# A change to a kernel

A Trainium2 kernel in Tile. Each change is traced through the code before it is run; then its result is given, and at the end why.

## The inputs

From the reference program:

~~~python
D_MODEL = 1024
BATCH = 1
SEQ = 512
DEPTH = 2
LRU_WIDTH = D_MODEL
LRU_BLOCKS = 8
LRU_BLOCK_W = LRU_WIDTH // LRU_BLOCKS
CONV_W = 4
LRU_C = 8.0
MLA_HEADS = 8
QK_NOPE = 128
QK_ROPE = 64
QK_HEAD = QK_NOPE + QK_ROPE
V_HEAD = D_MODEL // MLA_HEADS
Q_RANK = 256
KV_RANK = 128
ROPE_THETA = 10000.0
Q_BLOCK = 128
D_FF = -(-8 * D_MODEL // (3 * 256)) * 256
EPS = 1e-6
D_IN = LRU_WIDTH + Q_RANK + KV_RANK + QK_ROPE + 2 * D_MODEL
IN_SPLIT_POINTS = (LRU_WIDTH,
                   LRU_WIDTH + Q_RANK,
                   LRU_WIDTH + Q_RANK + KV_RANK,
                   LRU_WIDTH + Q_RANK + KV_RANK + QK_ROPE,
                   LRU_WIDTH + Q_RANK + KV_RANK + QK_ROPE + D_MODEL)
DEPTH_2 = 1
D_MIX = D_MODEL
MLSTM_WIDTH = D_MIX // 2
MLSTM_HEADS = 4
MLSTM_HEAD_DIM = MLSTM_WIDTH // MLSTM_HEADS
MLSTM_CHUNK = 64
CONV_WIDTH = 4
POOL_WIDTH = D_MIX - MLSTM_WIDTH
POOL_WINDOWS = (2, 4, 8, 16)
POOL_GROUPS = len(POOL_WINDOWS)
N_EXPERTS = 32
TOP_K = 4
def setup_inputs(seed=0):
    out = dict(first_inputs(seed))
    for name, value in second_inputs(seed + 1).items():
        if name != "x":
            out[name + "_2"] = value
    return out
def setup_inputs(seed=0):
    import zlib
    import numpy as np
    out = dict(_drawn_inputs(seed))
    spreads = {}
    factors = {'lru_ba': 8.0,
     'lru_bx': 4.388,
     'q_norm_g': 8.0,
     'kv_norm_g': 5.631,
     'ig_b_2': 64.0,
     'b_gate_2': 8.0,
     'b_up_2': 24.771,
     'b_down_2': 8.0,
     'head_norm_g_2': 2.855}
    for name, (base, spread) in spreads.items():
        noise = np.random.default_rng([zlib.crc32(name.encode()), seed]).standard_normal(out[name].shape)
        drawn = base * np.exp(spread * noise) if base else spread * noise
        out[name] = __import__('jax').numpy.asarray(drawn.astype(out[name].dtype))
    for name, factor in factors.items():
        out[name] = (out[name] * factor).astype(out[name].dtype)
    return out
~~~

## The kernel

This version passes the check below. Parts that the changes do not touch are left out, as marked.

~~~python
import numpy as _np
import concourse.bass as bass
import concourse.tile as tile
from concourse import mybir
from contextlib import ExitStack
F32 = mybir.dt.float32
F32R = mybir.dt.float32r
BF16 = mybir.dt.bfloat16
I32 = mybir.dt.int32
U32 = mybir.dt.uint32
AF = mybir.ActivationFunctionType
OP = mybir.AluOpType
# ... lines 13 to 15 left out
P = 128
T = 512
# ... lines 18 to 25 left out
HALF = (slice(0, T // 2), slice(T // 2, T))
# ... lines 27 to 35 left out
def _constants():
# ... lines 37 to 59 left out
    c[:, C_CAP:C_CAP + NE] = _np.array([sum(s) for s in SLOTS])[None, :]
    c[:, C_FEW:C_FEW + NE] = _np.array([sum(s) for s in FEW[0]])[None, :]
# ... lines 62 to 173 left out
class _Kernel:
# ... lines 175 to 196 left out
        self.nc.tensor.matmul(ps, l, r, start=first, stop=last)
# ... lines 198 to 201 left out
    def split(self, src, hi, lo):
        self.nc.scalar.activation(hi, src, AF.Copy)
        self.nc.vector.tensor_sub(lo, src, hi.bitcast(F32))
    def load(self, n):
        nc = self.nc
        while self.next < len(COLS) and len(self.ready) < n:
# ... lines 208 to 210 left out
            lo = self.st.tile([P, 1024], F32R, tag="wlo", name="wlo", bufs=3)
            raw = self.st.tile([P, 1024], F32, tag="raw", name="raw", bufs=self.nraw)
            nc.sync.dma_start(raw[:, :c], self.a["ws"][self.off[i]:self.off[i] + P * c].rearrange("(p c) -> p c", p=P))
            self.split(raw[:, :c], hi[:, :c], lo[:, :c])
            self.ready.append((hi, lo))
    def stream(self):
        self.load(3)
        if self.aside:
            self.aside.pop(0)()
        return self.ready.pop(0)
    def pair_steps(self, rhs, ps):
        ps += [self.acc(), self.acc()]
        n = len(rhs)
        for k0 in range(0, n, 4):
            hi, lo = self.stream()
            for k in range(k0, min(k0 + 4, n)):
                for m in range(2):
                    c = ((k - k0) * 2 + m) * P
                    self.lin(ps[m], (hi[:, c:c + P], lo[:, c:c + P]), rhs[k], k == 0, k == n - 1)
            yield
    def pair_mm(self, rhs):
        ps = []
        for _ in self.pair_steps(rhs, ps):
# ... lines 234 to 239 left out
    def pair_halves(self, rhs, after=None):
        n = len(rhs)
        w = self.take((n + 3) // 4)
        ps = [self.acc(), self.acc()]
        for z in range(2):
# ... lines 245 to 247 left out
            for k, r in enumerate(rhs):
                hi, lo = w[k // 4]
                for m in range(2):
                    c = (k % 4 * 2 + m) * P
                    self.lin(ps[m][:, s], (hi[:, c:c + P], lo[:, c:c + P]), (r[0][:, s], r[1][:, s]), k == 0, k == n - 1)
# ... lines 253 to 255 left out
    def rsqrt(self, src, n, eps, w):
        nc = self.nc
        v = self.sm(w, "rv%d" % w)
        nc.vector.tensor_scalar(v, src, 1.0 / n, eps, op0=OP.mult, op1=OP.add)
        return self.rsqrt_of(v, w)
    def rsqrt_of(self, v, w):
# ... lines 262 to 267 left out
        for _ in range(3):
# ... lines 269 to 282 left out
    def colsum(self, tiles, n=4):
        ps = self.aux()
# ... lines 285 to 289 left out
    def bcast(self, col, n=4, ps=None):
# ... lines 291 to 294 left out
        if ps is None:
# ... lines 296 to 298 left out
    def square_into(self, s, src, first, scale=1.0):
        nc = self.nc
        if first:
            nc.scalar.activation(s, src, AF.Square, scale=scale)
        else:
            q = self.tmp.tile([P, T], F32, tag="sq", name="sq", bufs=2)[:, :src.shape[1]]
            nc.scalar.activation(q, src, AF.Square, scale=scale)
# ... lines 306 to 430 left out
    def lead(self, h):
        nc, tc = self.nc, self.tc
        qs = self.aux()
        for k in range(KD):
            q = self.t()
            nc.scalar.activation(q, self.X[k], AF.Square)
            for j in range(4):
                w = slice(j * P, (j + 1) * P)
                self.mm(qs[:, w], q[:, w], self.ones, j == 0 and k == 0, j == 3 and k == KD - 1)
        rb = self.bcast(self.inv_rms(qs.rearrange("p (j q) -> p j q", j=4)[:, :, 0], 4))
        ps = [self.acc(), self.acc(), self.acc(), self.pts(), self.pts(), self.pts()]
        with tc.tile_pool(name="ada0", bufs=1, reuse_waits="tile", side="right") as pool:
            for k in range(KD):
# ... lines 444 to 450 left out
                self.norm_tile(0, 0, 1, k, rb, slice(0, T))
                for m in range(6):
                    hi, lo = w[m // 2]
                    c = (k % 4 * 2 + m % 2) * P
                    self.lin(ps[m], (hi[:, c:c + P], lo[:, c:c + P]), h[k], k == 0, k == KD - 1)
# ... lines 456 to 479 left out
    def pair(self, pool, shape, tag, bufs=1):
# ... lines 481 to 491 left out
    def mixer(self, l, h, ps):
        nc, tc = self.nc, self.tc
        with ExitStack() as c:
# ... lines 495 to 507 left out
            def norm_q(x):
                self.norm_small([r for r, _ in x], [q for _, q in x], 256,
# ... lines 510 to 526 left out
            def gated(c):
                for f in (2 * c, 2 * c + 1):
                    nc.vector.scalar_tensor_tensor(YA[f], sga.pop(f), 1.0, YA[f], op0=OP.add, op1=OP.mult)
# ... lines 530 to 540 left out
            def attend(f):
                po = self.attend(pa, heads[f // 2], f % 2, sc.pop(f))
                av[f] = self.t()
                nc.vector.scalar_tensor_tensor(av[f], sgb.pop(f), 1.0, po, op0=OP.add, op1=OP.mult)
# ... lines 545 to 550 left out
            steps = {"x": lru_in, "q": lambda n: norm_q([squares(p) for p in (self.pair_mm(h) if l else ps[4:])]),
# ... lines 552 to 554 left out
                     "y": lambda f: nc.gpsimd.tensor_add(YA[f], YA[f], av.pop(f))}
# ... lines 556 to 561 left out
            if l == 0:
                while self.aside:
                    self.aside.pop(0)()
# ... lines 565 to 580 left out
    def residual(self, m, ps, g, s=slice(0, T)):
        x = self.X[m][:, s]
        self.nc.vector.scalar_tensor_tensor(x, ps, g, x, op0=OP.mult, op1=OP.add)
    def square_x(self, m, s=slice(0, T)):
# ... lines 585 to 639 left out
    def proj_k(self, pool, hd, ckv):
        hd["w"] = wh, wl = self.stream()
        hd["k"] = []
        for i in range(2):
            ps = self.acc()
            c = slice(i * P, (i + 1) * P)
# ... lines 646 to 649 left out
    def proj_v(self, pool, hd, ckv):
        wh, wl = hd["w"]
        V = self.pair(pool, [P, 4, 256], "V")
        for jj in range(2):
            ps = self.acc()
            for j in range(2):
                s = slice((2 * jj + j) * P, (2 * jj + j + 1) * P)
# ... lines 657 to 661 left out
    def scores(self, pool, hd, i, kr):
        nc = self.nc
        pt = [self.pts() for _ in range(3)]
        nc.vector.memset(pt[2][:, 256:384], 0.0)
        for b in range(4):
            n = (b + 1) * P
            nn = max(n, 256)
            qs = slice(b * P, (b + 1) * P)
# ... lines 670 to 686 left out
    def attend(self, pool, hd, i, pt):
# ... lines 688 to 694 left out
        for j in range(4):
            src, o, n = ((0, 0, 512), (1, 0, 384), (2, 0, 256), (2, 256, 256))[j]
            v = slice(i * P, (i + 1) * P)
            self.lin(po[:, T - n:], (V[0][:, j, v], V[1][:, j, v]),
                     (pts[src][0][:, o:o + n], pts[src][1][:, o:o + n]), j == 0, j == 3)
        return po
    def ffn(self, l, h, pool, fill, done):
        nc = self.nc
        for half in range(2):
# ... lines 704 to 712 left out
            for m in range(0, KD, 2):
                if l == 0 and half and m == KD - 2:
                    self.last_pair(acts, 0, 40, (1, 0, 1))
                    break
# ... lines 717 to 830 left out
    def second_mixer(self):
        nc, tc = self.nc, self.tc
        h = list(zip(self.hh, self.hl))
        with ExitStack() as c:
# ... lines 835 to 843 left out
            for kk in range(0, KD, 2):
                hi, lo = self.stream()
# ... lines 846 to 850 left out
                for i in range(2):
                    for j in range(4):
                        s = slice(j * P, (j + 1) * P)
                        self.lin(ps[j], (h[kk + i][0][:, s], h[kk + i][1][:, s]),
                                 (hi[:, 512 * i:512 * i + 512], lo[:, 512 * i:512 * i + 512]),
# ... lines 856 to 950 left out
    def head_scores(self, pool, hd, q, k, M, E, sel):
# ... lines 952 to 958 left out
        for j in range(4):
            n = T - j * P
            nn = max(n, 256)
            s = slice(j * P, (j + 1) * P)
# ... lines 963 to 976 left out
    def head_sums(self, pool, hd, V, M, E, sel):
# ... lines 978 to 983 left out
        v = slice(n_ * P, (n_ + 1) * P)
# ... lines 985 to 1054 left out
    def split_rows(self, out, src):
        nc, g = self.nc, slice(NE, 2 * NE)
        nc.scalar.activation(out, src, AF.Copy)
        nc.vector.tensor_sub(out[g], src[g], out[g].bitcast(F32))
# ... lines 1059 to 1068 left out
    def router_tiles(self, m):
# ... lines 1070 to 1075 left out
        for k in (m, m + 1):
            f, g = slice(k * P, (k + 1) * P), slice((k - m) * P, (k - m + 1) * P)
# ... lines 1078 to 1083 left out
        f = slice(m * P, (m + 2) * P)
# ... lines 1085 to 1099 left out
        for j in range(4):
            nc.vector.scalar_tensor_tensor(lg[:, j], lp[:, NE * j:NE * j + NE], r[:, j:j + 1], self.rows[:, 8:8 + NE],
                                           op0=OP.mult, op1=OP.add)
            nc.vector.max(m8[:, j], lg[:, j])
            nc.vector.max_index(i8[:, j], m8[:, j], lg[:, j])
        ix = keep([P, 4, 4], "ix")
        nc.vector.tensor_copy(ix, i8[:, :, 0:4])
        for j in range(4):
            nc.scalar.activation(self.XN[:, j], self.XN[:, j], AF.Copy, scale=r[:, j:j + 1])
            nc.scalar.dma_start(self.H2[j * P:(j + 1) * P, :], self.XN[:, j])
        eq = rt.tile([P, 16, NE], F32, tag="XT", name="eq", bufs=2)
        nc.vector.tensor_tensor(eq, ix.rearrange("p j k -> p (j k)")[:, :, None].to_broadcast([P, 16, NE]),
                                e32[:, None, :].to_broadcast([P, 16, NE]), op=OP.is_equal)
        sel = keep([P, 4, NE], "sel")
        nc.vector.reduce_sum(sel, eq.rearrange("p (j k) e -> p j e k", k=4), axis=AX.X)
        selb = keep([P, 4, 3, NE], "selb", BF16)
        nc.vector.tensor_copy(selb, sel[:, :, None, :].to_broadcast([P, 4, 3, NE]))
        pp = self.pts()
        for j in range(4):
            for i in range(j + 1):
                self.mm(pp[:, NE * j:NE * j + NE], self.trib if i == j else self.onesb, selb[:, i, 0], j == 0, False)
        for j in range(4):
            self.mm(pp[:, 4 * NE:5 * NE], self.onesb, selb[:, j, 0], False, j == 3)
        pc = self.pts()
        for j in range(4):
            self.mm(pc[0:96, 0:1], selb[:, j].rearrange("p a e -> p (a e)"), self.onesb[:, 0:1], j == 0, j == 3)
        g4 = keep([P, 4, 4], "g4")
        nc.vector.tensor_sub(g4, m8[:, :, 0:4], m8[:, :, 0:1].to_broadcast([P, 4, 4]))
        nc.scalar.activation(g4, g4, AF.Exp)
        self.pos = hold([P, 4, NE], "pos")
        nc.vector.scalar_tensor_tensor(self.pos, pp[:, 0:4 * NE].rearrange("p (j e) -> p j e", j=4), 1.0, sel, op0=OP.add,
                                       op1=OP.mult)
        nc.vector.tensor_scalar(self.pos, self.pos, -1.0, None, op0=OP.add)
        self.cc = hold([96, 1], "cc")
        nc.vector.tensor_copy(self.cc, pc[0:96, 0:1])
        self.krow = hold([P, NE], "krow")
        nc.vector.scalar_tensor_tensor(self.krow, pp[:, 4 * NE:5 * NE], 32.0, cst[:, C_KEY:C_KEY + NE], op0=OP.mult,
                                       op1=OP.subtract)
        gs = keep([P, 4], "gs")
        nc.vector.reduce_sum(gs, g4, axis=AX.X)
        nc.vector.tensor_scalar(gs, gs, 1.702, None, op0=OP.mult)
        nc.vector.reciprocal(gs, gs)
        nc.vector.tensor_mul(g4, g4, gs[:, :, None].to_broadcast([P, 4, 4]))
        nc.vector.tensor_mul(eq, eq, g4.rearrange("p j k -> p (j k)")[:, :, None].to_broadcast([P, 16, NE]))
        self.G = hold([P, 4, 3, NE], "G")
        nc.vector.reduce_sum(self.G[:, :, 0], eq.rearrange("p (j k) e -> p j e k", k=4), axis=AX.X)
        nc.gpsimd.tensor_copy(self.G[:, :, 1:3], self.G[:, :, 0:1].to_broadcast([P, 4, 2, NE]))
        self.gate0 = hold([P, 4, 6], "gate0", BF16)
        self.parts(self.gate0[:, :, 0:3], self.G[:, :, 0, 0], keep([P, 4], "gr0"))
        nc.gpsimd.tensor_copy(self.gate0[:, :, 3:6], self.tok)
    def parts(self, out, src, tmp):
        nc = self.nc
        for i in range(3):
            z = out[i] if isinstance(out, list) else out[..., i]
            nc.vector.tensor_copy(z, tmp if i else src)
            if i < 2:
                nc.vector.tensor_sub(tmp, tmp if i else src, z)
    def rank(self, tp):
# ... lines 1158 to 1164 stand in the diff
            nc.tensor.transpose(t0[0:NE, j * P:(j + 1) * P], self.pos[:, j], self.ident)
        pT = mo.tile([P, T], F32R, tag="g", name="pT", bufs=2)[0:NE]
        nc.scalar.activation(pT, t0[0:NE], AF.Copy)
        t1 = bank()
        for j in range(4):
            nc.tensor.transpose(t1[0:96, j * P:(j + 1) * P], self.G[:, j].rearrange("p a e -> p (a e)"), self.ident)
        self.gT = gT = mo.tile([P, T], F32R, tag="g", name="gT", bufs=2)[0:96]
        kc = keep([96, 1], "kc")
        nc.vector.scalar_tensor_tensor(kc, self.cc, 32.0, cst[0:96, C_KEYC:C_KEYC + 1], op0=OP.mult, op1=OP.subtract)
        cmp_ = keep([96, NE], "cmp")
        nc.vector.tensor_scalar(cmp_, self.krow[0:96], kc, None, op0=OP.is_gt)
        rk = keep([96, 1], "rk")
        nc.vector.reduce_sum(rk, cmp_, axis=AX.X)
        self.perm = hold([96, NE], "perm", F32R)
        nc.vector.tensor_scalar(self.perm, e32[0:96], rk, None, op0=OP.is_equal)
        pb = keep([NE, NE], "permb", BF16)
        nc.vector.tensor_copy(pb, self.perm[0:NE].bitcast(F32))
        t2 = bank()
        self.mm(t2[0:1, 0:NE], self.p32b[0:NE], pb, True, True)
        self.order = hold([1, NE], "order", I32)
        nc.vector.tensor_copy(self.order, t2[0:1, 0:NE])
        self.orderf = hold([1, NE], "orderf")
        nc.vector.tensor_copy(self.orderf, t2[0:1, 0:NE])
        self.split_rows(gT, t1[0:96])
        t3 = bank()
        for j in range(4):
            self.mm(t3[:, NE * j:NE * j + NE], pT[:, j * P:(j + 1) * P], self.perm[0:NE], j == 0, j == 3)
        self.posS = hold([P, 4, NE], "posS")
        nc.vector.tensor_copy(self.posS, t3[:, 0:4 * NE].rearrange("p (j e) -> p j e", j=4))
        self.posB = hold([P, 4, NE], "posB")
        nc.vector.tensor_scalar(self.posB, self.posS, -128.0, None, op0=OP.add)
        t4 = bank()
        for j in range(4):
            self.mm(t4[:, NE * j:NE * j + NE], gT[0:64, j * P:(j + 1) * P], self.perm[0:64], j == 0, j == 3)
        self.gates = hold([P, 4, NE, 6], "gates", BF16)
        nc.gpsimd.tensor_copy(self.gates[..., 3:6], self.tok[:, :, None, :].to_broadcast([P, 4, NE, 3]))
        self.parts(self.gates[..., 0:3], t4[:, 0:4 * NE].rearrange("p (j e) -> p j e", j=4),
                   mo.tile([P, 4, NE], F32, tag="bs", name="gr", bufs=4))
        cnt = mo.tile([NE, P], F32R, tag="bs", name="cnt", bufs=4)
        nc.gpsimd.tensor_copy(cnt, self.cc[0:NE].to_broadcast([NE, P]))
        t5 = bank()
        self.mm(t5[:, 0:NE], cnt, self.perm[0:NE], True, True)
        self.count = hold([P, NE], "count")
        nc.vector.tensor_copy(self.count, t5[:, 0:NE])
        over = keep([1, NE], "over")
        nc.vector.tensor_tensor(over, self.count[0:1], cst[0:1, C_FEW:C_FEW + NE], op=OP.is_gt)
        most = keep([1, 1], "most")
        nc.vector.reduce_max(most, over, axis=AX.X)
        self.many = hold([1, 1], "many", I32)
        nc.vector.tensor_copy(self.many, most)
    def down_bias_rows(self):
        nc, mo = self.nc, self.mo
        b = mo.tile([P, D], F32, tag="yy", name="bd", bufs=3)[0:96]
        for i in range(3):
            nc.scalar.dma_start(b[NE * i:NE * i + NE].rearrange("e (q c) -> e q c", q=4),
                                self.a["bias"][:, 2].rearrange("(e q) c -> e q c", q=4))
        self.bd = mo.tile([P, D], F32R, tag="yy", name="bdr", bufs=3)[0:96]
        nc.scalar.activation(self.bd, b, AF.Copy, scale=1.702)
        g = slice(2 * NE, 3 * NE)
        nc.vector.scalar_tensor_tensor(self.bd[g], b[g], 1.702, self.bd[g].bitcast(F32), op0=OP.mult, op1=OP.subtract)
    def down_bias(self, j):
# ... lines 1226 to 1232 stand in the diff
    def overflow_list(self):
        nc, cst, rp, mo = self.nc, self.cst, self.rp, self.mo
        e32, cap = cst[:, C_E32:C_E32 + NE], cst[:, C_CAP:C_CAP + NE]
        sh = [P, 16, NE]
        w = [self.slot() for _ in range(3)]
        nb, end, beg, ex, oe, zero = (w[0][:, 64 * i:64 * i + NE] for i in range(6))
        nc.vector.tensor_sub(ex, self.count, cap)
        nc.vector.tensor_scalar(nb, ex, 0.5, None, op0=OP.is_gt)
        for c in (128.5, 256.5, 384.5):
            nc.vector.scalar_tensor_tensor(nb, ex, c, nb, op0=OP.is_gt, op1=OP.add)
        nc.vector.memset(zero, 0.0)
        nc.vector.tensor_tensor_scan(end, nb, zero, initial=0.0, op0=OP.add, op1=OP.add)
        nc.vector.tensor_sub(beg, end, nb)
        self.nover = rp.tile([1, 1], I32, name="nover")
        nc.vector.tensor_copy(self.nover, end[0:1, NE - 1:NE])
        m, q = (x.rearrange("p (i e) -> p i e", e=NE) for x in w[1:])
        it = e32[:, 0:16, None].to_broadcast(sh)
        row = lambda x: x[:, None, :].to_broadcast(sh)
        nc.vector.tensor_tensor(m, it, row(beg), op=OP.is_ge)
        nc.vector.tensor_tensor(q, it, row(end), op=OP.is_lt)
        nc.vector.tensor_mul(m, m, q)
        self.orank = rp.tile([P, 16], F32, name="orank")
        nc.vector.tensor_mul(q, m, row(e32))
        nc.vector.reduce_sum(self.orank, q, axis=AX.X)
        self.obase = rp.tile([P, 16], F32, name="obase")
        nc.vector.tensor_sub(q, it, row(beg))
        nc.vector.scalar_tensor_tensor(q, q, 128.0, row(cap), op0=OP.mult, op1=OP.add)
        nc.vector.tensor_mul(q, q, m)
        nc.vector.reduce_sum(self.obase, q, axis=AX.X)
        nc.vector.tensor_mul(q[0:1], m[0:1], self.orderf[:, None, :].to_broadcast([1, 16, NE]))
        nc.vector.reduce_sum(oe[0:1, 0:16], q[0:1], axis=AX.X)
        self.oexp = rp.tile([1, 16], I32, name="oexpi")
        nc.vector.tensor_copy(self.oexp, oe[0:1, 0:16])
    def overflow(self):
        nc, tc, mo = self.nc, self.tc, self.mo
        SP = mybir.EngineType.SP
        e32 = self.cst[:, C_E32:C_E32 + NE]
        n = nc.values_load(self.nover[0:1, 0:1], min_val=0, max_val=16)
        with tc.For_i(0, n, 1) as it:
            w = lambda shape, name, dt=F32: mo.tile(shape, dt, name=name, tag=name)
            rk, ba, ei = w([P, 1], "o_rk"), w([P, 1], "o_ba"), w([1, 1], "o_ei", I32)
            nc.vector.tensor_copy(rk, self.orank[:, bass.ds(it, 1)])
            nc.vector.tensor_copy(ba, self.obase[:, bass.ds(it, 1)])
            nc.vector.tensor_copy(ei, self.oexp[:, bass.ds(it, 1)])
            e = nc.values_load(ei[0:1, 0:1], engines=(SP,), min_val=0, max_val=NE - 1)
            m = w([P, NE], "o_m")
            nc.vector.tensor_scalar(m, e32, rk, None, op0=OP.is_equal)
            q = w([P, 4, NE], "o_q")
            mb = m[:, None, :].to_broadcast([P, 4, NE])
            nc.vector.tensor_mul(q, self.posS, mb)
            pos = w([P, 4], "o_pos")
            nc.vector.reduce_sum(pos, q, axis=AX.X)
            nc.vector.tensor_scalar(pos, pos, ba, None, op0=OP.subtract)
            g = w([P, 4, 6], "o_gate", BF16)
            nc.vector.tensor_copy(g[:, :, 3:6], self.tok)
            part = w([P, 4], "o_part")
            for i in range(3):
                nc.vector.tensor_mul(q, self.gates[:, :, :, i], mb)
# ... lines 1291 to 1296 left out
            bs = mo.tile([96, P], BF16, tag="bs", name="bs", bufs=4)
# ... lines 1298 to 1309 left out
            self.catch_up()
# ... lines 1311 to 1316 left out
                                    pos[:, :, None, None].to_broadcast([P, 4, 2, n]), op=OP.is_equal)
        else:
            b["oh"] = b["oh"][:, :, 0:n]
            nc.vector.tensor_tensor(b["oh"], cst[:, None, C_IO:C_IO + n].to_broadcast([P, 4, n]),
                                    pos[:, :, None].to_broadcast([P, 4, n]), op=OP.is_equal)
        return b
    def find(self, b, gate):
        nc, cst, mo = self.nc, self.cst, self.mo
        rows, n = b["n"], P if b["twin"] else b["n"]
        ip = self.tps()
        for j in range(4):
            self.mm(ip[0:n, 0:6], b["oh"][:, j], gate(j), j == 0, j == 3)
        s = self.sm(6, "ips")
        nc.scalar.activation(s[0:n], ip[0:n, 0:6], AF.Copy)
        q = self.sm(1, "iq")
        nc.vector.tensor_scalar(q[0:n], s[0:n, 5:6], cst[0:n, C_NPAD:C_NPAD + 1], cst[0:n, C_PAD:C_PAD + 1], op0=OP.mult,
                                op1=OP.add)
        b["idx"] = self.small.tile([P, 1], I32, tag="idx", name="idx", bufs=6)
        nc.vector.scalar_tensor_tensor(b["idx"][0:n], s[0:n, 3:4], s[0:n, 4:5], q[0:n], op0=OP.add, op1=OP.add)
        self.ng += 1
        b["x"] = x = self.xgs[:, self.ng % XG]
        nc.gpsimd.indirect_dma_start(out=x[0:rows], out_offset=None, in_=self.H2[:, :],
                                     in_offset=bass.IndirectOffsetOnAxis(ap=b["idx"][0:rows, 0:1], axis=0),
                                     bounds_check=T - 1, oob_is_err=False)
        b["g"] = self.small.tile([P, 1], F32, tag="gsl", name="gsl", bufs=6)
        nc.vector.scalar_tensor_tensor(b["g"][0:n], s[0:n, 0:1], s[0:n, 1:2], s[0:n, 2:3], op0=OP.add, op1=OP.add)
    def fetch(self, b):
        nc, mo, n = self.nc, self.mo, b["n"]
        turned = lambda tp, k, i: nc.tensor.transpose(tp[:, i * n:(i + 1) * n], b["x"][0:n, k * P:(k + 1) * P],
                                                      self.ident[0:n, 0:n])
        def small():
            tp = self.tps()
            for k in range(KD):
                turned(tp, k, k)
            if b["twin"]:
                b["xt"] = xt = mo.tile([P, KD, n], F32, tag="xf", name="xf", bufs=2)
                nc.scalar.activation(xt.rearrange("p k s -> p (k s)"), tp, AF.Copy)
            else:
                b["xt"] = xt = mo.tile([P, KD, P], F32R, tag="xn", name="xn", bufs=1)
                self.split(tp.rearrange("p (k s) -> p k s", k=KD), xt[:, :, 0:n], xt[:, :, n:P])
        def part(c):
            if c == 0:
                self.nx += 1
                b["xt"] = [x[:, self.nx % 2] for x in self.xts]
            tp = self.tps()
            for k in range(4):
                turned(tp, 4 * c + k, k)
            self.split(tp, *(x[:, 512 * c:512 * c + 512] for x in b["xt"]))
        return [small] if n == 64 else [lambda: part(0), lambda: part(1)]
    def rings(self, z):
        nraw, nw = (NRAW - RAW0, AHEAD + 1 - EARLY) if z else (RAW0, EARLY)
        self.raws += list(self.wp[z].tile([P, nraw, 2048], F32, name="raw").rearrange("p n c -> n p c"))
        self.ws += list(self.wp[z].tile([P, nw, 2, 1024], F32R, name="w").rearrange("p n h c -> n p h c"))
    def tps(self):
        return self.ps2.tile([P, T], F32, tag="tps", name="tps", bufs=2)
    def chunks(self, e, whole=False):
        return [[(self.wrow("wgu", e, 4 * n + c), whole) for c in range(4)] for n in range(2)] + [
            (self.wrow("wd", e, c), whole) for c in ((0, 2, 1, 3) if whole else range(4))]
    def queue(self, srcs):
# ... lines 1376 to 1386 stand in the diff
                nc.sync.dma_start(self.raw, src)
            raw = self.raw[:, 1024 * i:1024 * i + 1024]
            if whole:
                self.halves.append((raw, None))
                continue
            w = self.ws[self.nsplit % (AHEAD + 1)]
            self.nsplit += 1
# ... lines 1394 to 1401 stand in the diff
            self.later.pop(0)()
    def product(self, p, b, x, k, w, first, last):
        n, (hi, lo) = b["n"], w
        if n == 64:
            if first:
                self.mm(p, x[:, k], hi, True, False)
            self.mm(p[0:n], x[:, k, 0:n], lo, False, False)
            if not first:
                self.mm(p, x[:, k], hi, False, last)
        else:
            s = slice(k * P, (k + 1) * P)
            self.lin(p, (x[0][:, s], x[1][:, s]), (hi, lo), first, last)
    def gate_up(self, n, bsel, blocks, among=()):
        nc, mo = self.nc, self.mo
# ... lines 1416 to 1422 stand in the diff
                k = 2 * c + i
                for p, b in zip(ps, blocks):
                    for s in range(2):
                        w = slice(s * T, (s + 1) * T)
                        self.product(p[s], b, b["xt"], k, [x if x is None else x[:, w] for x in wt], k == 0, k == KD - 1)
                        if k == 0:
                            o = s * D + n * T
                            self.mm(p[s][0:b["n"]], bsel[:, 0:b["n"]], self.bias[:, o:o + T], False, False)
                self.step(among, k)
        for p, b in zip(ps, blocks):
            b["u%d" % n] = self.slot()[0:b["n"]]
            self.later += self.gated(p, b["n"], b["u%d" % n])
    def step(self, among, k):
# ... lines 1436 to 1442 stand in the diff
                r = p[64 - 64 * s:128 - 64 * s]
                self.mm(r, b["xt"][:, k], w[:, s * T:(s + 1) * T], k == 0, k == KD - 1)
            if k == 0:
                for s in range(2):
                    o = s * D + n * T
                    self.mm(p[64 - 64 * s:128 - 64 * s], bsel[:, 0:64], self.bias[:, o:o + T], False, False)
            self.step(among, k)
        b["u%d" % n] = u = self.slot()[0:64]
        g = self.mo.tile([P, T], F32, tag="g", name="g", bufs=2)[0:64]
        nc = self.nc
        self.later += [lambda: nc.scalar.activation(g, p[64:P], AF.Silu, scale=1.702),
                       lambda: nc.vector.tensor_scalar(u, p[0:64], 8.0, -6.0, op0=OP.min, op1=OP.max),
                       lambda: nc.vector.scalar_tensor_tensor(u, g, SILU7, u, op0=OP.min, op1=OP.mult)]
    def gated(self, p, m, u):
        nc = self.nc
        g = self.mo.tile([P, T], F32, tag="g", name="g", bufs=2)[0:m]
        s = [g, u] if m < P else p
        def total(i):
            if m < P:
                nc.scalar.activation(s[i], p[i][m:P], AF.Copy)
                nc.vector.tensor_add(s[i], p[i][0:m], s[i])
        def up():
            total(1)
            nc.vector.tensor_scalar(u, s[1], 8.0, -6.0, op0=OP.min, op1=OP.max)
        return [lambda: total(0), lambda: nc.scalar.activation(g, s[0], AF.Silu, scale=1.702), up,
                lambda: nc.vector.scalar_tensor_tensor(u, g, SILU7, u, op0=OP.min, op1=OP.mult)][0 if m < P else 1:]
    def turn(self, blocks, n):
        nc, mo = self.nc, self.mo
        self.catch_up()
        for b in blocks:
            m, u = b["n"], b["u%d" % n]
            tp = self.tps()
            for k in range(4):
                nc.tensor.transpose(tp[:, k * m:(k + 1) * m], u[:, k * P:(k + 1) * P], self.ident[0:m, 0:m])
            if b["twin"]:
                h = mo.tile([P, 4, m], F32, tag="hf", name="hf", bufs=3)
                nc.scalar.activation(h.rearrange("p k s -> p (k s)"), tp[:, 0:256], AF.Copy)
            elif m == 64:
                h = mo.tile([P, T], F32R, tag="hTh", name="hn", bufs=4).rearrange("p (k s) -> p k s", k=4)
                self.split(tp[:, 0:256].rearrange("p (k s) -> p k s", k=4), h[:, :, 0:m], h[:, :, m:P])
            else:
                h = self.pair(mo, [P, T], "hT", bufs=4)
                self.split(tp, *h)
# ... lines 1486 to 1492 stand in the diff
                for z in range(2):
                    k, w = 2 * i + z, slice(z * T, (z + 1) * T)
                    for p, b in zip(ps, blocks):
                        self.product(p, b, b["h%d" % c], k, [x[:, w] for x in wt], c == 0 and k == 0, c == 1 and k == 3)
        for p, b in zip(ps, blocks):
            if n == 0:
                b["y"] = mo.tile([P, D], F32, tag="yy", name="yy", bufs=3)
            self.later += self.scaled(p, b, n)
        if len(blocks) > 1:
# ... lines 1502 to 1508 stand in the diff
            for k in range(4):
                x = slice(k % 2 * T, k % 2 * T + T)
                for z in range(2):
                    self.mm(rows[z], b["h%d" % c][:, k], w[2 * z + k // 2][:, x], c == 0 and k == 0, c == 1 and k == 3)
        b["y"] = y = self.mo.tile([P, D], F32, tag="yy", name="yy", bufs=3)
        def scale(z):
            nc.scalar.activation(y[0:64, z * T:(z + 1) * T], rows[z], AF.Copy, scale=b["g"][64 * z:64 * z + 64])
        self.later += [lambda: scale(0), lambda: scale(1), lambda: self.scatter(b)]
    def scatter(self, b):
        m = b["n"]
        self.nc.gpsimd.indirect_dma_start(out=self.acc_d[:, :],
                                          out_offset=bass.IndirectOffsetOnAxis(ap=b["idx"][0:m, 0:1], axis=0),
                                          in_=b["y"][0:m], in_offset=None, compute_op=OP.add)
    def scaled(self, p, b, n):
        nc, m = self.nc, b["n"]
        y = b["y"][0:m, n * T:(n + 1) * T]
        def low():
            nc.scalar.activation(y, p[m:P], AF.Copy)
        def scale():
            if m == P:
                nc.scalar.activation(y, p, AF.Copy, scale=b["g"])
            else:
                nc.vector.tensor_add(y, p[0:m], y)
                nc.scalar.activation(y, y, AF.Copy, scale=b["g"][0:m])
        return ([low] if m < P else []) + [scale] + ([lambda: self.scatter(b)] if n else [])
    def wrow(self, name, e, c):
        return self.a[name][bass.ds(e, 1), c].rearrange("a p c -> p (a c)")
    def first_weights(self):
        self.todo, self.halves, self.later, self.nsplit, self.nload = [], [], [], 0, 0
        self.raws, self.ws = [], []
        self.rings(0)
        self.chosen = [self.chunks(0)]
        self.queue(self.chosen[0][0] + self.chosen[0][1])
        self.split_ahead(EARLY)
    def experts(self):
        nc, mo = self.nc, self.mo
        self.rings(1)
        self.us, self.nu, self.nx = mo.tile([P, 4, T], F32, name="u"), 0, 0
        self.xts = self.pair(mo, [P, 2, D], "xt")
        self.xgs, self.ng = mo.tile([P, XG, D], F32, name="xg"), 0
        nc.gpsimd.memset(self.xgs, 0.0)
        b = self.block(self.pos[:, :, 0], P)
        self.find(b, lambda j: self.gate0[:, j])
        self.split_ahead(AHEAD + 1)
        self.down_bias_rows()
        with self.tc.tile_pool(name="rank", bufs=1, reuse_waits="tile") as tp:
            self.rank(tp)
        for j in range(4):
            self.down_bias(j)
        for f in self.fetch(b):
            f()
        cur = self.selector(NE - 1), [b]
        self.gate_up(0, *cur)
        self.catch_up()
        many = nc.values_load(self.many[0:1, 0:1], min_val=0, max_val=1)
        state = lambda: (list(self.todo), list(self.halves), self.nsplit, self.nload, self.raw, self.nu, self.nx, self.ng)
        kept, first = state(), dict(b)
        with self.tc.If(many == 0) as fits:
            self.ranked(cur, *FEW)
        with fits.Else():
            self.todo, self.halves, self.nsplit, self.nload, self.raw, self.nu, self.nx, self.ng = kept
            b.clear()
            b.update(first)
            self.ranked(cur, SLOTS, RANKS, True)
            self.overflow()
    def selector(self, r):
        bs = self.mo.tile([96, P], BF16, tag="bs", name="bs", bufs=4)
        self.nc.gpsimd.tensor_copy(bs, self.perm[:, r:r + 1].bitcast(F32).to_broadcast([96, P]))
        return bs
    def ranked(self, cur, slots, ranks, more=False):
        nc, mo = self.nc, self.mo
        SP = mybir.EngineType.SP
        order = list(self.chosen)
        def blocks_of(r):
            return [self.block(p[:, :, r], n, slots[r] == (64,)) for p, n in zip((self.posS, self.posB), slots[r])]
        def start(r, blocks):
            for b in blocks:
                self.find(b, lambda j: self.gates[:, j, r])
            e = nc.values_load(self.order[0:1, r:r + 1], engines=(SP,), min_val=0, max_val=NE - 1)
            order.append(self.chunks(e, slots[r] == (64,)))
            return self.selector(r), blocks
        def down(blocks):
            if blocks[0]["twin"]:
                return self.down_twin(blocks[0])
            for n in range(2):
                self.down(n, blocks)
        def tiles(blocks, us):
            c = sum(0.9 if b["twin"] else 1.4 if b["n"] == P else 0.95 for b in blocks)
            return max(0, min(KD - 1, int(us / c)))
# ... lines 1598 to 1604 stand in the diff
            for f in self.fetch(nxt[1][0]):
                f()
            for i in range(1, NE):
                prev, cur = cur, nxt
                self.queue(order[i - 1][2:] + order[i][1])
                among = [(tiles(cur[1], 4), lambda: self.turn(prev[1], 1))]
                if i + 1 < NE:
                    r = ranks[i]
                    found, got = blocks_of(r), []
                    among.insert(0, (tiles(cur[1], 2), lambda: got.append(start(r, found))))
                self.gate_up(0, *cur, among)
                if i + 1 < NE:
                    nxt = got[0]
                    self.queue(order[i + 1][0])
                else:
                    self.queue(order[i][2:])
                if i == 1 and more:
                    self.overflow_list()
                down(prev[1])
                self.gate_up(1, *cur, [(0, lambda: self.turn(cur[1], 0))] +
                             (fetches(cur[1], nxt[1], 4) if i + 1 < NE else []))
            self.catch_up()
            self.turn(cur[1], 1)
            down(cur[1])
            self.catch_up()
    def finish_start(self):
        self.nf = self.mo.tile([P, D], F32, tag="xn", name="nf", bufs=1)
        self.nc.scalar.dma_start(self.nf, self.a["nfrow"].to_broadcast([P, D]))
    def finish(self):
        nc, mo = self.nc, self.mo
        xs = []
        for j in range(4):
            if j % 2 == 0:
                w = self.raws[j // 2]
            x = w[:, D * (j % 2):D * (j % 2) + D]
            (nc.scalar if j % 2 else nc.sync).dma_start(x, self.acc_d[j * P:(j + 1) * P, :])
            xs.append(x)
        for j, x in enumerate(xs):
            q = mo.tile([P, D], F32, tag="yy", name="yy", bufs=3)
            s = self.sm(1, "fs")
            if j % 2:
                nc.vector.scalar_tensor_tensor(q, x, 1.0, x, op0=OP.mult, op1=OP.mult, accum_out=s)
            else:
                nc.scalar.activation(q, x, AF.Square, accum_out=s)
            r = self.inv_rms(s, 1, 1e-5)
            nc.vector.scalar_tensor_tensor(x, x, r, self.nf, op0=OP.mult, op1=OP.mult)
# ... lines 1651 to 1656 stand in the diff
EARLY = 2
CU = 1
CV = 6
SGB = 2
AHEAD = 3
SLOTS = [(128, 128)] * 2 + [(128, 64)] * 5 + [(128,)] * 9 + [(64,)] * 15 + [(128,)]
RANKS = [16, 17, 0, 18, 7, 19, 1, 20, 21, 8, 22, 2, 9, 23, 3, 24, 25, 4, 26, 27, 5, 28, 10, 11, 29, 6, 30, 12, 13, 14, 15]
FEW = ([(128, 128)] * 2 + [(128, 64)] * 3 + [(128,)] * 6 + [(64,)] * 20 + [(128,)],
       [11, 0, 12, 13, 5, 14, 2, 15, 16, 6, 17, 18, 1, 19, 20, 7, 21, 22, 3, 23, 24, 8, 25, 26, 4, 27, 28, 9, 29, 10, 30])
def _build(tc, a, out):
    with ExitStack() as ctx:
        k = _Kernel(ctx, tc, a, out)
        k.dram = ctx.enter_context(tc.tile_pool(name="dram", bufs=1, space=DRAM))
        routed, router = ExitStack(), ExitStack()
        pool = lambda n, **kw: tc.tile_pool(name=n, bufs=1, reuse_waits="tile", **kw)
        with pool("psum", space=PSUM) as k.psum:
            with ExitStack() as dense:
                k.main = dense.enter_context(pool("main"))
                k.tmp = dense.enter_context(pool("tmp"))
                k.st = dense.enter_context(pool("stream"))
                k.right = ExitStack()
                with pool("tables") as k.tab:
                    k.setup()
                    k.first_block()
                with k.right:
                    y = k.second_mixer()
                k.rp = routed.enter_context(pool("routed", side="right"))
                k.wp = [routed.enter_context(pool("weights0", side="right"))]
                k.first_weights()
                k.router_start(router.enter_context(pool("router", side="right")), k.rp)
                k.out_mixer(y, k.router_tiles)
            k.route(k.rp)
            router.close()
        k.mo = ctx.enter_context(pool("moe"))
        k.wp.append(ctx.enter_context(pool("weights1")))
        k.ps2 = ctx.enter_context(pool("psum2", space=PSUM))
        k.experts()
        k.finish_start()
        k.finish()
        routed.close()
def kernel(**inputs):
    import concourse.bacc as _bacc
    from concourse.bass_utils import run_bass_kernel_spmd as _run
    nc = _bacc.Bacc("TRN2", target_bir_lowering=False, num_devices=1)
    laid = _layout(inputs)
    arrays, a = {}, {}
    for name, v in laid.items():
        arrays["in_" + name] = v
        a[name] = nc.dram_tensor("in_" + name, v.shape, mybir.dt.from_np(v.dtype), kind="ExternalInput").ap()
    out = nc.dram_tensor("out_0_dram", (1, T, D), F32, kind="ExternalOutput").ap()
    with tile.TileContext(nc) as tc:
        _build(tc, a, out)
    r = _run(nc, [arrays], core_ids=[0])
    return r.results[0]["out_0_dram"]
~~~

## The check

Each version is built for the chip and then run in the instruction-level simulator with its race detector on. The run must end, and the outputs must be finite and agree with the reference within bounds. A version can fail by a data race, a semaphore race, a deadlock, NaN or inf, wrong values, a read of memory that it has not written, or a refusal by the build. The simulator fills memory that was never written with NaN and refuses most reads of bytes that still belong to an earlier tile. Tile gives a tile its slot at its first write; tiles of one tag take their slots in the order in which the code first writes them, while other ready work may be reordered; a deadlock over slots is found when the kernel is built.

## Change 1, to the kernel above

~~~diff
--- before.py
+++ after.py
@@ -1158,7 +1158,7 @@
         nc, cst, rp, mo = self.nc, self.cst, self.rp, self.mo
         hold = lambda shape, name, dt=F32: rp.tile(shape, dt, name=name)
         keep = lambda shape, name, dt=F32: tp.tile(shape, dt, name=name)
-        bank = lambda: self.ps2.tile([P, T], F32, tag="gu", name="gu", bufs=4)
+        bank = lambda: self.ps2.tile([P, T], F32, tag="gu", name="gu", bufs=6)
         e32, p32 = cst[:, C_E32:C_E32 + NE], cst[:, C_P32:C_P32 + 1]
         t0 = bank()
         for j in range(4):
@@ -1226,7 +1226,7 @@
         nc = self.nc
         y = self.mo.tile([P, D], F32, tag="yy", name="yb", bufs=3)
         for n in range(2):
-            p, w = self.ps2.tile([P, T], F32, tag="dn", name="dn", bufs=2), slice(n * T, (n + 1) * T)
+            p, w = self.ps2.tile([P, T], F32, tag="gu", name="dn", bufs=6), slice(n * T, (n + 1) * T)
             self.mm(p, self.gT[:, j * P:(j + 1) * P], self.bd[:, w], True, True)
             nc.scalar.activation(y[:, w], p, AF.Copy)
         nc.gpsimd.dma_start(self.acc_d[j * P:(j + 1) * P, :], y, accum_op=OP.add)
@@ -1376,11 +1376,8 @@
         self.todo += [(s, i, w) for s, w in srcs for i in range(2)]
     def split_ahead(self, n):
         nc = self.nc
-        while self.todo and len(self.halves) < 2 * NRAW - 6:
-            src, i, whole = self.todo[0]
-            if not whole and sum(lo is not None for _, lo in self.halves) >= n:
-                break
-            self.todo.pop(0)
+        while self.todo and len(self.halves) < n:
+            src, i, whole = self.todo.pop(0)
             if i == 0:
                 self.raw = self.raws[self.nload % NRAW]
                 self.nload += 1
@@ -1394,8 +1391,8 @@
             self.split(raw, w[:, 0], w[:, 1])
             self.halves.append((w[:, 0], w[:, 1]))
     def weights(self):
+        self.catch_up(CU + len(self.later) // CV)
         self.split_ahead(AHEAD + 1)
-        self.catch_up(CU + len(self.later) // CV)
         return self.halves.pop(0)
     def catch_up(self, n=None):
         for _ in range(len(self.later) if n is None else min(n, len(self.later))):
@@ -1416,7 +1413,7 @@
         among = list(among)
         if blocks[0]["twin"]:
             return self.gate_up_twin(n, bsel, blocks[0], among)
-        ps = [[self.ps2.tile([P, T], F32, tag="gu", name="gu", bufs=4) for _ in range(2)] for _ in blocks]
+        ps = [[self.ps2.tile([P, T], F32, tag="gu", name="gu", bufs=6) for _ in range(2)] for _ in blocks]
         for c in range(4):
             for i in range(2):
                 wt = self.weights()
@@ -1436,7 +1433,7 @@
         while among and (among[0][0] <= k or k == KD - 1):
             among.pop(0)[1]()
     def gate_up_twin(self, n, bsel, b, among):
-        p = self.ps2.tile([P, T], F32, tag="gu", name="gu", bufs=4)
+        p = self.ps2.tile([P, T], F32, tag="gu", name="gu", bufs=6)
         for k in range(KD):
             w, _ = self.weights()
             for s in range(2):
@@ -1486,7 +1483,7 @@
             b["h%d" % n] = h
     def down(self, n, blocks):
         nc, mo = self.nc, self.mo
-        ps = [self.ps2.tile([P, T], F32, tag="dn", name="dn", bufs=2) for _ in blocks]
+        ps = [self.ps2.tile([P, T], F32, tag="gu", name="dn", bufs=6) for _ in blocks]
         for c in range(2):
             for i in range(2):
                 wt = self.weights()
@@ -1502,7 +1499,7 @@
             self.catch_up()
     def down_twin(self, b):
         nc = self.nc
-        p = self.ps2.tile([P, T], F32, tag="dn", name="dn", bufs=2)
+        p = self.ps2.tile([P, T], F32, tag="gu", name="dn", bufs=6)
         rows = (p[0:64], p[64:P])
         for c in range(2):
             w = [self.weights()[0] for _ in range(4)]
@@ -1598,7 +1595,7 @@
         def fetches(cur, nxt, us):
             k = tiles(cur, us)
             return [(k + i, f) for i, f in enumerate([f for b in nxt for f in self.fetch(b)])]
-        with self.tc.manual_schedule(engines={mybir.EngineType.PE}):
+        with self.tc.manual_schedule(engines=IN_ORDER):
             nxt = start(ranks[0], blocks_of(ranks[0]))
             self.queue(order[1][0])
             self.gate_up(1, *cur, [(0, lambda: self.turn(cur[1], 0))])
@@ -1651,6 +1648,7 @@
             (nc.scalar if j % 2 else nc.sync).dma_start(self.out[0, j * P:(j + 1) * P, :], x)
 SILU7 = 11.914 / (1.0 + _np.exp(-11.914))
 ASIDE = (3, 1)
+IN_ORDER = {mybir.EngineType.PE, mybir.EngineType.Activation, mybir.EngineType.DVE}
 NRAW = 9
 RAW0 = 5
 XG = 2
~~~

### Trace

1. The hunks, in order.
 - `rank`: `bank` keeps tag "gu" and goes from 4 to 6 buffers.
 - `down_bias`: `p` moves from "dn" (2) to "gu" (6).
 - `split_ahead`: the stop rule becomes `len(self.halves) < n`, counting whole and split halves alike. It touches `raws`, `ws`, `halves` and `todo`.
 - `weights`: `catch_up` now precedes `split_ahead`.
 - `gate_up`, `gate_up_twin`: "gu" with 6.
 - `down`, `down_twin`: "dn" becomes "gu" with 6.
 - `ranked`: `manual_schedule` covers `IN_ORDER` instead of PE only.
 - Module level: `IN_ORDER` holds PE, Activation and DVE.

2. PSUM space. A `[P, T]` F32 tile is 2 KiB, one bank. Before: gu 4 + dn 2 + tps 2 = 8. After: gu 6 + tps 2 = 8. The Trainium skill's PSUM page gives 8 banks per partition, so it fits. Every printed user of "gu" now says 6, and no printed "dn" tag remains.

3. Accumulation bits on banks that change role. Does each new user start cleanly? `down` starts with `c == 0 and k == 0`, `gate_up` with `k == 0`, and `down_twin` starts both `rows[0]` and `rows[1]`. The PSUM page says that a first matmul clears the bank only in the quadrants it writes, so rows 0 to 63 and rows 64 to 127 do not disturb each other. In the 64-row form, `self.mm(p, x[:, k], hi, True, False)` covers all 128 rows before `p[0:n]` is added to. Closed.

4. `split_ahead` early on. `first_weights` calls it with EARLY = 2: halves go 0, 1, 2 and stop, using `ws[0]`, `ws[1]` and `raws[0]`. Before `rings(1)`, `ws` has 2 entries, so that is in range. `experts` then calls it with 4 after `rings(1)`: `ws[2]`, `ws[3]`, `raws[1]`. Nine raws and four ws exist by then.

5. Is a `ws` slot rewritten before its matmul is in the code? With 4 in the list, one is popped and used; the next `weights` finds 3 and splits into `nsplit % 4`, the slot of the half just used. In `gate_up` and `down` the matmuls stand between two `weights` calls. `down_twin` is the exception: `w = [self.weights()[0] for _ in range(4)]` pops four before use. Those are whole halves with `None` as second member, living in `raws`. Any split halves added meanwhile number at most 4, and the slots they take belong to halves popped and consumed earlier. Closed by `len(self.halves) < n`.

6. Is a raw rewritten while held? In `down_twin` four held halves cover 2 raws, and four listed halves span at most 3. Five is below NRAW = 9. A split half's raw is read at once by `self.split(raw, ...)`. An `i == 1` half uses `self.raw` set by its `i == 0` partner, still popped consecutively; both branches of the `If` begin from `kept`, which includes `self.raw`. Closed.

7. Does the weight stream stay aligned? Gate/up parts have 4 chunks = 8 halves, matching 8 `weights` calls in either form. Down has 4 chunks = 8 halves: `down` takes 4 per n, `down_twin` 4 per c. At i = 1 the list holds order[1][0], then order[0][2:], order[1][1], then order[2][0]; consumption is `gate_up(0)`, `down(prev)`, `gate_up(1)`. At i = 31, `order[i][2:]` feeds the last `down`. A shorter look-ahead does not alter the order or empty the list before a pop.

8. The in-order engines. PE waiting for a "gu" slot whose readers come later in code would now hang if ACT or DVE stood behind something needing PE. So, are all readers that a slot needs emitted before its first write? Live tiles are counted in code order.
 - Two-block experts: ranks 0 to 4 in FEW, 0 to 6 in SLOTS. FEW order 11, 0, 12, 13, 5, 14, 2, 15, ... puts twins on both sides of each. SLOTS order does too, except 2 followed by 9, a one-block expert. No two two-block experts are adjacent.
 - `gate_up(1)` of a two-block expert leaves up to 4 pending. The following `gate_up(0)` adds 1 (twin) or 2 (rank 9): 5 or 6, before counting the `catch_up` now ahead of it. That fits 6.
 - A twin followed by two blocks: 1 + 4 = 5.

9. `gate_up(0)` to `down(prev)`. In the former, `turn(prev[1], 1)` runs `catch_up()` in full by k = 7, so only cur's tiles remain. Cur (128, 64) gives 3 + 4 = 7 deferred items and 4 tiles. Prev is then a twin: `down_twin` calls `weights` four times before writing p, leaving 7, 5, 4, 3, 2 items; p makes at most 5 tiles. Four more calls drain the rest. `later` gains 3, and `gate_up(1)` adds 4 tiles to p: 5. Cur (128, 128) has 6 items: 4, 3, 2, 1, again enough.
 Prev two-block with cur a twin: 1 + 2 = 3. With cur 9: 2 + 2 = 4, and each `down` ends in `catch_up()` since `len(blocks) > 1`. Closed.

10. One-block runs, SLOTS 12, 13, 14, 15: `gate_up(1)` leaves 2, `gate_up(0)` adds 2, total 4. Then `down(0)` with 3 items pending drains 1 per call over 4 calls; `down(1)` and `gate_up(1)` bring 1 + 2. At the tail, `catch_up`, `turn`, `down`, `catch_up` leave nothing pending.

11. Other rings under fixed ACT and DVE order.
 - "tps" (2): every tile in `find`, `fetch` and `turn` is read right after it is written.
 - "g" (2): `gated` items run silu, up, product for one block before the next, and earlier `gT` ends with `down_bias`.
 - "hTh" (4): prev h0 and h1 are at most 4, consumed by `down(prev)` before cur's h0.
 - "hf" (3): at most 2.
 - "xf" (2): cur and next. "xn" (1): a (128, 64) expert never neighbours another.
 - `xts` (2 positions): (128, 128) takes both, but its neighbours are twins using "xf"; 2 to 9 takes one each.
 - "yy" (3): two written, scatters emitted by `catch_up()`.
 - "idx" and "gsl" (6): prev, cur and next total at most 4.
 The buffer count of "oh" is in left-out lines; its tiles are made by `blocks_of` and consumed by the following `find`, as before.

12. The swap in `weights`. Does a deferred item read something that `split_ahead` should have made first? The items touch `p`, `g`, `u`, `y`, `b["g"]` and `b["idx"]`, never `raws` or `ws`. Emptying `later` sooner cannot move a `u` write ahead of its old reader: the item is queued only after `self.slot()`. With ring depth 4, `overflow_list` takes 3 slots at i = 1 while the rank-16 twin holds 1. That is 4, with prev's u1 already turned.

13. Outside the manual region. `rank` uses t0 to t5, each read in code; t1 is read after t2 starts, leaving few live. `down_bias` reads each p immediately. `gate_up(0)` is followed by `catch_up()` before the `If`, so no bank crosses it with readers pending.

14. Names. `IN_ORDER` is bound when the module loads and read only when `ranked` runs; `mybir` is imported. PE and SP are already used from `EngineType`; whether Activation and DVE are spelled so cannot be proved from the printed lines, though the DMA page writes `{SP, Activation}` for issuing engines. No operand changes engine or memory.

15. Weighing. The riskiest access is PE's first write of a "gu" bank with ACT and DVE fixed in order. It closes because `RANKS` never puts two-block experts side by side, so the count peaks at 6 before the leading `self.catch_up(CU + len(self.later) // CV)`. With the rings sound in code order, that order is itself executable and no cycle appears. The forecast is a pass, with leftover risk in the unseen lines.

Verdict before the run: it passes the check (chance of passing: 84 in 100).

### Result

The version passed the check. It also gave the right result on a Trainium2 chip.

## Why change 1 passed

A near version deadlocked:

~~~text
DeadlockException: Deadlock detected!
Tile bs_14536 (needed by I-14537, InstTensorCopy from kernel.py::1573) is waiting for a slot of tag 'bs' (without tag= or offset=, a tile's tag is its name) of pool 'moe' (bufs=4); all of that tag's slots are held by bs_13454, bs_13723, bs_13943, bs_14282.
Tile gu_13897 (needed by I-13913, InstMatmult from kernel.py::197) is waiting for a slot of tag 'gu' (without tag= or offset=, a tile's tag is its name) of pool 'psum2' (bufs=4); all of that tag's slots are held by gu_13823, gu_13894, gu_13895, gu_13896.
If the tiles on a line above must be live at the same time, raise bufs= for their tag or give some of them another tag.
[cut]
~~~

From that version to this one:

~~~diff
--- before.py
+++ after.py
@@ -1159,5 +1159,5 @@
         hold = lambda shape, name, dt=F32: rp.tile(shape, dt, name=name)
         keep = lambda shape, name, dt=F32: tp.tile(shape, dt, name=name)
-        bank = lambda: self.ps2.tile([P, T], F32, tag="gu", name="gu", bufs=4)
+        bank = lambda: self.ps2.tile([P, T], F32, tag="gu", name="gu", bufs=6)
         e32, p32 = cst[:, C_E32:C_E32 + NE], cst[:, C_P32:C_P32 + 1]
         t0 = bank()
@@ -1227,5 +1227,5 @@
         y = self.mo.tile([P, D], F32, tag="yy", name="yb", bufs=3)
         for n in range(2):
-            p, w = self.ps2.tile([P, T], F32, tag="dn", name="dn", bufs=2), slice(n * T, (n + 1) * T)
+            p, w = self.ps2.tile([P, T], F32, tag="gu", name="dn", bufs=6), slice(n * T, (n + 1) * T)
             self.mm(p, self.gT[:, j * P:(j + 1) * P], self.bd[:, w], True, True)
             nc.scalar.activation(y[:, w], p, AF.Copy)
@@ -1414,5 +1414,5 @@
         if blocks[0]["twin"]:
             return self.gate_up_twin(n, bsel, blocks[0], among)
-        ps = [[self.ps2.tile([P, T], F32, tag="gu", name="gu", bufs=4) for _ in range(2)] for _ in blocks]
+        ps = [[self.ps2.tile([P, T], F32, tag="gu", name="gu", bufs=6) for _ in range(2)] for _ in blocks]
         for c in range(4):
             for i in range(2):
@@ -1434,5 +1434,5 @@
             among.pop(0)[1]()
     def gate_up_twin(self, n, bsel, b, among):
-        p = self.ps2.tile([P, T], F32, tag="gu", name="gu", bufs=4)
+        p = self.ps2.tile([P, T], F32, tag="gu", name="gu", bufs=6)
         for k in range(KD):
             w, _ = self.weights()
@@ -1484,5 +1484,5 @@
     def down(self, n, blocks):
         nc, mo = self.nc, self.mo
-        ps = [self.ps2.tile([P, T], F32, tag="dn", name="dn", bufs=2) for _ in blocks]
+        ps = [self.ps2.tile([P, T], F32, tag="gu", name="dn", bufs=6) for _ in blocks]
         for c in range(2):
             for i in range(2):
@@ -1500,5 +1500,5 @@
     def down_twin(self, b):
         nc = self.nc
-        p = self.ps2.tile([P, T], F32, tag="dn", name="dn", bufs=2)
+        p = self.ps2.tile([P, T], F32, tag="gu", name="dn", bufs=6)
         rows = (p[0:64], p[64:P])
         for c in range(2):
~~~

The place where it could most easily have broken is PE's first write of a "gu" bank in a two-block `gate_up(0)`, now that `manual_schedule(engines=IN_ORDER)` covers Activation and DVE too.

The near version had 4 "gu" banks. Its message shows `gu_13897` waiting while `gu_13823`, `gu_13894`, `gu_13895` and `gu_13896` hold all four. The last four numbers are consecutive, as the list `ps` of a two-block expert makes them. `gu_13823` is likely the bank of the preceding twin's `gate_up(1)`. `RANKS` and `FEW` put such twins before two-block experts.

That twin leaves three deferred items. The first `weights()` emits one, the Silu. The read of `p[0:64]` comes only at the second call, after PE's first write of the fourth new bank in code. So 1 + 4 = 5 banks are needed. With PE alone in order, the late reader could likely be scheduled earlier. The message does not name this ordering. The `bs` wait is likely a follow-on of selectors ahead of stalled matmuls.

Here `gate_up` and `gate_up_twin` say `bufs=6`, with `down` and `down_twin` on the same tag. The highest count, taken before the leading `catch_up`, is 4 + 2 = 6, at ranks 2 then 9 of `SLOTS`; that call emits two of the seven deferred items, which read both banks of the first block, so 2 + 2 = 4 remain when the new banks are first written. The total stays 6 + 2 "tps" = 8 banks. The rule comes from the message: a tile waits while its tag's slots are held. The bank total comes from the PSUM page.

The trace in hindsight. Steps 8 and 9 decided it: they count 1 + 4 = 5 for a twin before a two-block expert, the case in the near version's message, and 4 + 2 = 6 as the highest count, before the leading `catch_up`. Step 11 leaves out the "bs" ring, which the message also names; the pass settles it. Its "oh" ring and the way `self.slot()` in step 12 walks `self.us` rest on left-out lines; the depth of 4 is printed in `experts`. Step 14's doubt over the spelling of `Activation` and `DVE` is settled by the build. Step 8 asks for a reader standing behind PE's work but does not say how the listed engines are ordered against each other; that remains likely only.

To carry over. When more engines are fixed in code order, count for each PSUM tag the banks whose deferred readers come later in code than the next tile's first write, across each pair of neighbouring experts, and compare the peak with `bufs`.
